# A change to a kernel

A Trainium2 kernel in Tile. Each change is traced through the code before it is run; then its result is given, and at the end why.

## The inputs

From the reference program:

~~~python
D_MODEL = 1024
BATCH = 1
SEQ = 256
DEPTH = 1
NSA_HEADS = 8
NSA_KV_GROUPS = 2
NSA_HPG = NSA_HEADS // NSA_KV_GROUPS
NSA_HEAD_DIM = 64
CMP_BLOCK = 32
CMP_STRIDE = 16
CMP_HIDDEN = 256
SLC_BLOCK = 64
SLC_COUNT = 16
WINDOW = 512
Q_BLOCK = 128
ROPE_THETA = 500000.0
ROPE_DIM = NSA_HEAD_DIM // 4
RET_HEADS = 4
RET_HEAD_DIM = 128
RET_CHUNK = 128
RET_ROT_BASE = 10000.0
MLP_HIDDEN = 4 * D_MODEL
NORM_EPS = 1e-6
NEG = -1e30
BIG = 1e30
NSA_Q_W = NSA_HEADS * NSA_HEAD_DIM
NSA_KV_W = NSA_KV_GROUPS * NSA_HEAD_DIM
RET_W = RET_HEADS * RET_HEAD_DIM
IN_SIZES = (NSA_Q_W, NSA_KV_W, NSA_KV_W, NSA_KV_W, NSA_KV_W, NSA_KV_W, NSA_KV_W, 3 * NSA_HEADS,
            RET_W, RET_W, RET_W, RET_W, D_MODEL, D_MODEL)
IN_WIDTH = sum(IN_SIZES)
MEM_LEN = 256
EPS = 1e-6
CHUNK = 64
SSD_D_INNER = D_MODEL
SSD_HEAD_DIM = 64
SSD_HEADS = SSD_D_INNER // SSD_HEAD_DIM
SSD_GROUPS = 2
SSD_STATE = 128
SSD_CONV = 4
SSD_CONV_CH = SSD_D_INNER + 2 * SSD_GROUPS * SSD_STATE
DT_MIN = 1e-3
def setup_inputs(seed=0):
    out = dict(first_inputs(seed))
    for name, value in second_inputs(seed + 1).items():
        if name != "x":
            out[name + "_2"] = value
    return out
def setup_inputs(seed=0):
    import zlib
    import numpy as np
    out = dict(_drawn_inputs(seed))
    spreads = {}
    factors = {'norm_mix': 2.808,
     'cmp_pos_k': 8.0,
     'cmp_pos_v': 2.811,
     'norm_mix_2': 2.838,
     'ssd_conv_b_2': 4.543,
     'ssd_norm_2': 5.445,
     'gla_b_a_2': 8.0,
     'gla_norm_2': 8.0,
     'norm_xattn_2': 8.0,
     'norm_mem_2': 8.0,
     'norm_ffn_2': 12.1,
     'norm_final_2': 8.011,
     'ssd_D_2': 8.0}
    for name, (base, spread) in spreads.items():
        noise = np.random.default_rng([zlib.crc32(name.encode()), seed]).standard_normal(out[name].shape)
        drawn = base * np.exp(spread * noise) if base else spread * noise
        out[name] = __import__('jax').numpy.asarray(drawn.astype(out[name].dtype))
    for name, factor in factors.items():
        out[name] = (out[name] * factor).astype(out[name].dtype)
    return out
~~~

## The kernel

This version passes the check below. Parts that the changes do not touch are left out, as marked.

~~~python
import math
from contextlib import ExitStack
from itertools import chain
import numpy as np
import ml_dtypes
import concourse.bass as bass
import concourse.bacc as bacc
import concourse.tile as tile
from concourse import mybir
from concourse.bass_utils import run_bass_kernel_spmd
F32 = mybir.dt.float32
F32R = mybir.dt.float32r
BF16 = mybir.dt.bfloat16
I32 = mybir.dt.int32
AF = mybir.ActivationFunctionType
OP = mybir.AluOpType
AX = mybir.AxisListType.X
P = 128
EPS = 1e-6
NEG = -1e30
NUNITS = 314
UNIT = 1024
WARM = 14
C_ID, C_TRI, C_RST, C_INV, C_MC, C_AV, C_I94, C_BM, C_SEL, C_N = 0, 128, 256, 512, 584, 614, 616, 646, 654, 670
A_PEK, A_PEV, A_CK2, A_CV2, A_N = 0, 16, 32, 288, 416
B_CONV, B_BA, B_DTB, B_AL, B_D, B_A2, B_N = 0, 60, 64, 80, 96, 112, 624
G_MIX, G_MLP, G_FIN, G_MIX2, G_XATT, G_MEM, G_FFN, G_FIN2, G_SSD, G_GLA, G_NUM = range(11)
BUFS = dict(
    raw=4, wh=8, wl=8, hh=5, hl=5, xr=2, g2=9, k2=14, gd=10, sc=24,
)
class Halves:
    def __init__(self, hi, lo):
        self.hi, self.lo = hi, lo
    def parts(self, k, ts=slice(None)):
        return self.hi[k // 4][:, k % 4, ts], self.lo[k // 4][:, k % 4, ts]
class Builder:
    def __init__(self, ctx, tc, d):
        self.tc, self.nc, self.d = tc, tc.nc, d
        self.pool = ctx.enter_context(tc.tile_pool(name="sb", bufs=1))
        self.psum = ctx.enter_context(tc.tile_pool(name="ps", bufs=1, space=bass.MemoryType.PSUM))
        self.n = 0
        self.keys = []
        self.have = {}
        self.stream = iter(())
    def T(self, tag, shape, dt=F32, bufs=None):
        self.n += 1
        return self.pool.tile(shape, dt, tag=tag, name=f"{tag}_{self.n}", bufs=bufs or BUFS.get(tag, 1))
    def S(self, n, tag="sc"):
        return self.T(tag, [P, n])
    def PS(self, tag="sm"):
        self.n += 1
        return self.psum.tile([P, 512], F32, tag=tag, name=f"{tag}_{self.n}", bufs={"acc": 4, "sm": 3, "po": 1}[tag])
    def pump(self, n=1):
        for _ in range(n):
            next(self.stream, None)
    def need(self, key):
        while key not in self.have:
            next(self.stream)
        return self.have.pop(key)
    def flush(self):
        for _ in self.stream:
            pass
    def load(self, w, c0, ncol, k, nk):
        nc = self.nc
        i = len(self.keys)
        self.keys.append((w, c0, ncol, k, nk))
        raw, wh, wl = self.T("raw", [P, UNIT]), self.T("wh", [P, UNIT], F32R), self.T("wl", [P, UNIT], F32R)
        m = nk * ncol
        nc.sync.dma_start(raw[:, :m], self.d["wbig"][i, :, :m])
        nc.scalar.copy(wh[:, :m], raw[:, :m])
        nc.vector.tensor_sub(wl[:, :m], raw[:, :m], wh[:, :m].bitcast(F32))
        cs = [slice(j * ncol, (j + 1) * ncol) for j in range(nk)]
        return [(wh[:, c], wl[:, c]) for c in cs]
    def units(self, w, c0, ncol, K, k0=0):
        n = UNIT // ncol
        return [x for k in range(k0, k0 + K, n) for x in self.load(w, c0, ncol, k, min(n, k0 + K - k))]
    def mm(self, out, lhsT, rhs, start, stop):
        self.nc.tensor.matmul(out, lhsT, rhs, start=start, stop=stop)
    def tr(self, out, src):
        n = src.shape[0]
        self.nc.tensor.transpose(out, src, self.ident[:n, :n])
    def split(self, hi, lo, src):
        return self.nc.scalar.copy(hi, src), self.nc.vector.tensor_sub(lo, src, hi.bitcast(F32))
    def tok_mm(self, o, src, ws, t):
        K = len(ws)
        for k, (wh, wl) in enumerate(ws):
            hi, lo = src.parts(k, slice(t * P, (t + 1) * P))
            self.mm(o, hi, wh, k == 0, False)
            self.mm(o, hi, wl, False, False)
            self.mm(o, lo, wh, False, k == K - 1)
    def gemm_tok(self, w, c0s, ncol, src, K=8, rest=None, mid=None, ahead=3, others=()):
        us, n = [], UNIT // ncol
        for c0 in c0s:
            us.append([])
            for k in range(0, K, n):
                with ExitStack() as order:
                    if rest and (c0 != c0s[0] or k >= ahead * n):
                        for x in self.first:
                            order.enter_context(self.tc.issue_after(x.ins))
                    us[-1] += self.load(w, c0, ncol, k, min(n, K - k))
                if c0 == c0s[0] and k // n in others:
                    others[k // n]()
        acc = [[self.PS("acc") for _ in range(2)] for _ in c0s]
        for t in range(2):
            if rest and t:
                rest()
            for g in range(len(c0s)):
                if mid and t and g == len(c0s) - 1:
                    mid(acc)
                self.tok_mm(acc[g][t][:, :ncol], src, us[g], t)
        return acc
    def s_tok(self, key, w, c0, ncol, src, done, K=8):
        acc = [self.PS("acc") for _ in range(2)]
        n = UNIT // ncol
        for k0 in range(0, K, n):
            ws = self.load(w, c0, ncol, k0, min(n, K - k0))
            for t in range(2):
                o = acc[t][:, :ncol]
                for j, (wh, wl) in enumerate(ws):
                    k = k0 + j
                    hi, lo = src.parts(k, slice(t * P, (t + 1) * P))
                    self.mm(o, hi, wh, k == 0, False)
                    self.mm(o, hi, wl, False, False)
                    self.mm(o, lo, wh, False, k == K - 1)
            if k0 + n < K:
                yield
        self.have[key] = done(acc)
        yield
    def s_feat(self, key, w, c0, src, done, K=8):
        acc = self.PS("acc")
        ws = self.units(w, c0, 256, K)
        self.feat_mm(acc, ws, src, 0)
        if K > 4:
            yield
        self.feat_mm(acc, ws, src, 1)
        self.have[key] = done(acc)
        yield
    def feat_mm(self, acc, ws, src, f):
        K = len(ws)
        o, fs = acc[:, f * 256:(f + 1) * 256], slice(f * P, (f + 1) * P)
        for k, (wh, wl) in enumerate(ws):
            hi, lo = src.parts(k)
            self.mm(o, wh[:, fs], hi, k == 0, False)
            self.mm(o, wh[:, fs], lo, False, False)
            self.mm(o, wl[:, fs], hi, False, k == K - 1)
    def gemm_feat(self, w, c0, src, K=8, tag="acc"):
        ws = self.units(w, c0, 256, K)
        acc = self.PS(tag)
        for f in range(2):
            self.feat_mm(acc, ws, src, f)
        return acc
    def gain(self, i, eng=None):
        g = [self.T("k2", [P, 512]) for _ in range(2)]
        for q in range(2):
            (eng or self.nc.gpsimd).dma_start(g[q], self.d["gains"][i:i + 1, q * 512:(q + 1) * 512].broadcast_to((P, 512)))
        return g
    def rstd(self, ssq, n, count, scale=1.0, eps=None):
        r = self.S(n)
        self.nc.vector.tensor_scalar(r, ssq, scale / count, scale * EPS if eps is None else eps * EPS, op0=OP.mult, op1=OP.add)
        return self.rsqrt(r, n)
    def rsqrt(self, r, n):
        r2 = self.S(n)
        self.nc.gpsimd.tensor_tensor(r2, r, self.mhalf[:, :n], op=OP.pow)
        return r2
    def norm_scale(self, src, junk):
        ssq = self.S(2)
        for q in range(2):
            self.nc.scalar.activation(junk[q], src[q], AF.Square, scale=1.0 / 32, accum_out=ssq[:, q:q + 1])
        r = self.S(1)
        self.nc.vector.tensor_scalar(r, ssq[:, 0:1], ssq[:, 1:2], EPS, op0=OP.add, op1=OP.add)
        return self.rsqrt(r, 1)
    def norm_rows(self, src, g, out=None):
        two = lambda x: x if isinstance(x, list) else [x[:, 0:512], x[:, 512:1024]]
        src = two(src)
        hn = [self.T("g2", [P, 512]) for _ in range(2)]
        r = self.norm_scale(src, hn)
        for q in range(2):
            self.nc.vector.scalar_tensor_tensor(hn[q] if out is None else two(out)[q], src[q], r, g[q], op0=OP.mult, op1=OP.mult)
        return hn
    def norm_T(self, src, g, t, dst):
        rows = self.norm_rows(src, g)
        def turn():
            for q, x in enumerate(rows):
                self.to_T(x, t, dst, 4, q)
        return turn
    def norm_next(self, i, change):
        g = self.gain(i)
        hT = self.newT()
        turns = []
        def then(t):
            turns.append(self.norm_T(self.xr[t], g, t, hT))
            if t == 0:
                turns[0]()
                self.first = self.mark
        change(then)
        return hT, turns[1]
    def newT(self, n=2):
        return Halves([self.T("hh", [P, 4, 256], F32R) for _ in range(n)], [self.T("hl", [P, 4, 256], F32R) for _ in range(n)])
    def to_T(self, rows, t, dst, n=8, b0=0):
        for k0 in range(0, n, 4):
            ps = self.PS()
            for j in range(4):
                self.tr(ps[:, j * P:(j + 1) * P], rows[:, (k0 + j) * P:(k0 + j + 1) * P])
            v = ps.rearrange("p (a b) -> p a b", a=4)
            ts = slice(t * P, (t + 1) * P)
            self.mark = self.split(dst.hi[b0 + k0 // 4][:, :, ts], dst.lo[b0 + k0 // 4][:, :, ts], v)
    def tanh_half(self, out, src):
        self.nc.scalar.activation(out, src, AF.Tanh, scale=0.5)
    def start(self):
# ... lines 210 to 217 left out
        for _ in range(WARM):
            self.mm(ps, zero[:, :P], zero, True, True)
        self.xr = [self.T("xr", [P, 1024]) for _ in range(2)]
        rows = [self.T("k2", [1, 512]) for _ in range(2)]
        for q, eng in enumerate((nc.sync, nc.scalar)):
            eng.dma_start(self.xr[0][:, q * 512:(q + 1) * 512], d["x"][0:P, q * 512:(q + 1) * 512])
            nc.gpsimd.dma_start(rows[q], d["gains"][G_MIX:G_MIX + 1, q * 512:(q + 1) * 512])
        self.cst = self.T("cst", [P, C_N])
# ... lines 226 to 235 left out
        self.ones = self.T("ones", [P, P], F32R)
        nc.scalar.copy(self.ones, ones)
    def first_norm(self, t, dst):
        nc = self.nc
        src = [self.xr[t][:, q * 512:(q + 1) * 512] for q in range(2)]
        hn = [self.T("g2", [P, 512]) for _ in range(2)]
        ssq = self.S(2)
        nc.scalar.activation(hn[0], src[0], AF.Square, scale=1.0 / 32, accum_out=ssq[:, 0:1])
# ... lines 244 to 250 left out
    def rope_tables(self):
        nc = self.nc
        pf = self.S(2)
        nc.vector.tensor_copy(pf, self.posi)
        inv = self.cst[:, C_INV:C_INV + 72]
        ang, k, r, a = [self.T("k2", [P, 2, 72]) for _ in range(4)]
        for t in range(2):
            nc.vector.tensor_scalar(ang[:, t], inv, pf[:, t:t + 1], None, op0=OP.mult)
        magic = 12582912.0
        nc.vector.tensor_scalar(k, ang, 1.0 / (2 * math.pi), magic, op0=OP.mult, op1=OP.add)
        nc.vector.tensor_scalar(k, k, magic, None, op0=OP.subtract)
        c1 = 6.28125
        c2 = 0.0019350051879882812
        c3 = 2 * math.pi - c1 - c2
        nc.vector.scalar_tensor_tensor(r, k, -c1, ang, op0=OP.mult, op1=OP.add)
        nc.vector.scalar_tensor_tensor(r, k, -c2, r, op0=OP.mult, op1=OP.add)
        nc.vector.scalar_tensor_tensor(r, k, -c3, r, op0=OP.mult, op1=OP.add)
        lim = 3.1415925
        nc.vector.tensor_scalar(r, r, lim, -lim, op0=OP.min, op1=OP.max)
        nc.scalar.activation(a, r, AF.Abs)
        hp = self.S(1)
        nc.vector.memset(hp, math.pi / 2)
        self.C = self.T("ropec", [P, 2, 2, 72])
        self.Sn = self.T("ropes", [P, 2, 2, 72])
        for h in range(2):
            nc.scalar.activation(self.C[:, :, h], a, AF.Sin, bias=hp, scale=-1.0)
            nc.scalar.activation(self.Sn[:, :, h], r, AF.Sin, scale=-1.0 if h == 0 else 1.0)
    def rope(self, out, x, t, nh, f0, nf, tmp):
        nc = self.nc
        shape = (P, nh, 2, nf)
        c = self.C[:, t, None, :, f0:f0 + nf].broadcast_to(shape)
        s = self.Sn[:, t, None, :, f0:f0 + nf].broadcast_to(shape)
        t1, t2 = tmp
        nc.vector.tensor_tensor(t1, x, c, op=OP.mult)
        nc.vector.tensor_tensor(t2[:, :, 0], x[:, :, 1], s[:, :, 0], op=OP.mult)
        nc.vector.tensor_tensor(t2[:, :, 1], x[:, :, 0], s[:, :, 1], op=OP.mult)
        nc.vector.tensor_tensor(out, t1, t2, op=OP.add)
    def rope16(self, rows, t, nh):
        v = rows.rearrange("p (h e) -> p h e", e=64)[:, :, 0:16].rearrange("p h (a b) -> p h a b", a=2)
        tmp = [self.T("rtmp", [P, nh, 2, 8], bufs=2) for _ in range(2)]
        self.rope(v, v, t, nh, 0, 8, tmp)
    def compress(self, src, pe, w1, w2v, is_v):
# ... lines 293 to 309 left out
        for q in range(4):
            for j, (wh, wl) in enumerate(self.load(w1, 0, 256, 4 * q, 4)):
                x = xs[q][:, j]
                self.mm(ph[:, :256], x, wh, q + j == 0, False)
                self.mm(ph[:, :256], x, wl, False, q + j == 6)
            self.pump()
        hs = self.T("k2", [P, 256])
        nc.scalar.copy(hs, ph[:, :256])
        pt = self.PS()
        for m in range(2):
# ... lines 320 to 345 left out
        vs = self.T("rtmp", [P, 2, 64], F32R, bufs=2)
        nc.scalar.copy(vs, v)
        nc.vector.tensor_sub(vs[64:96], v[64:96], vs[64:96].bitcast(F32))
        return vs
    def heads_T(self, kv, n, outs):
        kr = kv.rearrange("p (h e) -> p h e", e=64)
        for i in range(0, n, 4):
            m = min(4, n - i)
            dup = self.T("k2", [P, 4, 2, 64])
            self.nc.vector.tensor_copy(dup[:, :m], kr[:, i:i + m, None, :].broadcast_to((P, m, 2, 64)))
            for j in range(m):
                self.tr(outs[i // 4][:, j * P:(j + 1) * P], dup[:, j].rearrange("p a e -> p (a e)"))
    def rope_T(self, acc):
        xT = [self.T("g2", [P, 2, 256]) for _ in range(2)]
        for t in range(2):
            o = self.T("k2", [P, 4, 2, 64])
# ... lines 362 to 367 left out
            for i in range(2):
                self.nc.scalar.copy(xT[i][:, :, t * P:(t + 1) * P], ps[:, i * 256:(i + 1) * 256].rearrange("p (a b) -> p a b", a=2))
        return xT
    def keep(self, acc):
        out = []
        for t in range(2):
            x = self.T("g2", [P, 512])
            self.nc.scalar.copy(x, acc[t])
            out.append(x)
        return out
    def silu2(self, acc, mul=None):
        out = []
        for t in range(2):
            x = self.T("g2", [P, 512])
            self.tanh_half(x, acc[t])
            self.nc.vector.scalar_tensor_tensor(x, x, 1.0, acc[t], op0=OP.add, op1=OP.mult)
            if mul is not None:
                self.nc.gpsimd.tensor_tensor(x, x, mul, op=OP.mult)
            out.append(x)
        return out
    def gate_done(self, acc):
        x = self.T("g2", [P, 512])
        self.tanh_half(x, acc)
        return x
    def s_prod(self, gate, yT, w, K):
        def done(acc, i):
            m = self.have.pop(f"{gate}{i}")
            self.nc.vector.scalar_tensor_tensor(m, m, 1.0, acc, op0=OP.add, op1=OP.mult)
            return m
        for i in range(4):
            yield from self.s_feat(f"m{i}", w, i * 256, yT, lambda acc, i=i: done(acc, i), K)
    def stream1(self, hT):
        w = "w_in"
        yield from self.s_tok("rq", w, 1304, 512, hT, self.rope_T)
        yield from self.s_tok("rk", w, 1816, 512, hT, self.rope_T)
        yield from self.s_tok("rv", w, 2328, 512, hT, self.keep)
        yield from self.s_tok("rg", w, 2840, 512, hT, self.silu2)
        for i in range(8):
            yield from self.s_feat(f"{'ab'[i // 4]}{i % 4}", w, 3352 + i * 256, hT, self.gate_done)
    def nsa(self, hT, rest):
        nc, d = self.nc, self.d
        pa = self.T("par", [P, B_N])
        def second():
            nc.sync.dma_start(self.xr[1], d["x"][P:2 * P])
        def small():
            for x, y in ((self.cst[:, P:], d["cst"][:, P:]), (self.cb, d["cb"]), (self.cm, d["cm"]), (self.posi, d["pos"]), (pa[:, :A_N], d["para"])):
                nc.sync.dma_start(x, y)
        akv, aq = self.gemm_tok("w_in", (0, 512), 512, hT, rest=rest, ahead=1, others={1: second, 3: small})
        self.rope_tables()
        kcT, vcT = [self.T("gd", [P, 2, 256]) for _ in range(2)]
        V = [[self.T("gd", [P, 2, 3, 64], F32R) for _ in range(2)] for _ in range(2)]
        def keep_v(t, br, src):
            hi, lo = V[t]
            if br == 0:
                for x in V[t]:
                    nc.vector.tensor_scalar(x[:, :, 1], self.ones.bitcast(F32)[:, None, 0:64].broadcast_to((P, 2, 64)), 0.0, None, op0=OP.mult)
            self.split(hi[:, br, 0::2], lo[:, br, 0::2], src.rearrange("p (g e) -> p g e", g=2))
        Q = [self.T("gd", [P, 2, 256], F32R) for _ in range(4)]
        khi, klo = [self.T(tag, [P, 4, 256], F32R) for tag in ("hh", "hl")]
        gt = self.T("gates", [P, 2, 8, 3])
        kvs, qs = [], []
        for t in range(2):
            kvs.append(self.T("k2", [P, 384]))
            nc.scalar.copy(kvs[t], akv[t][:, :384])
            keep_v(t, 0, akv[t][:, 384:])
            qs.append(self.T("k2", [P, 512]))
            nc.scalar.activation(qs[t], aq[t], AF.Copy, scale=0.125)
        acc, = self.gemm_tok("w_in", (1024,), 280, hT)
        self.stream = self.stream1(hT)
        for t in range(2):
            ts = slice(t * P, (t + 1) * P)
            kv, q = kvs[t], qs[t]
            self.rope16(kv[:, 0:256], t, 4)
            ps, ps2 = self.PS(), self.PS()
            self.heads_T(kv, 6, (ps, ps2))
            v = ps.rearrange("p (h b) -> p h b", h=4)
            v2 = ps2.rearrange("p (h b) -> p h b", h=4)
            self.split(khi[:, 0:2, ts], klo[:, 0:2, ts], v[:, 2:4])
            for dst, s in ((kcT, v), (vcT, v2)):
                nc.vector.tensor_copy(dst[0:64, :, ts], s[0:64, 0:2])
                if t == 0:
                    nc.scalar.copy(dst[64:128, :, 0:127], s[64:128, 0:2, 1:128])
                else:
                    nc.scalar.copy(dst[64:128, :, 127:255], s[64:128, 0:2])
            self.rope16(q, t, 8)
            qps = (self.PS(), self.PS())
            self.heads_T(q, 8, qps)
            for i in range(4):
                pv = qps[i // 2][:, (i % 2) * 256:(i % 2 + 1) * 256].rearrange("p (a b) -> p a b", a=2)
                nc.scalar.copy(Q[i][:, :, ts], pv)
                low = Q[i][64:128, :, ts]
                nc.vector.tensor_sub(low, pv[64:128], low.bitcast(F32))
            self.pump()
        for t in range(2):
# ... lines 462 to 464 left out
            kv = self.T("k2", [P, P])
            nc.scalar.copy(kv, acc[t][:, 0:P])
            keep_v(t, 1, acc[t][:, P:256])
            self.rope16(kv, t, 2)
            ps = self.PS()
            self.heads_T(kv, 2, (ps,))
            ts = slice(t * P, (t + 1) * P)
            self.split(khi[:, 2:4, ts], klo[:, 2:4, ts], ps[:, 0:256].rearrange("p (a b) -> p a b", a=2))
        kcm = self.compress(kcT, pa[:, A_PEK:A_PEK + 16], "ck1", pa[:, A_CK2:A_CK2 + 256].rearrange("p (m e) -> p m e", m=2), False)
        vbd = self.compress(vcT, pa[:, A_PEV:A_PEV + 16], "cv1", pa[:, A_CV2:A_CV2 + 128].rearrange("p (m e) -> p m e", m=2), True)
        pcT = []
        for t in range(2):
            ps = self.PS()
            for h in range(8):
                self.mm(ps[:, h * 30:(h + 1) * 30], Q[h // 2][:, h % 2, t * P:(t + 1) * P], kcm[:, h // 4].rearrange("p i c -> p (i c)"), True, True)
            sc = self.T("cbt", [P, 8, 15], bufs=2)
            pv = ps[:, :240].rearrange("p (h i c) -> p h i c", h=8, i=2)
            nc.vector.tensor_tensor(sc, pv[:, :, 0], self.cst[:, None, C_MC + 15 * t:C_MC + 15 * (t + 1)].broadcast_to((P, 8, 15)), op=OP.add)
            nc.vector.tensor_tensor(sc, pv[:, :, 1], sc, op=OP.add)
            m = self.S(8)
            nc.vector.tensor_reduce(m, sc, axis=AX, op=OP.max)
            nc.vector.tensor_tensor(sc, sc, m[:, :, None].broadcast_to((P, 8, 15)), op=OP.subtract)
            nc.scalar.activation(sc, sc, AF.Exp)
            sm = self.S(8)
            nc.vector.tensor_reduce(sm, sc, axis=AX, op=OP.add)
            rc = self.S(8)
            nc.vector.reciprocal(rc, sm)
# ... lines 492 to 495 left out
            for g in range(2):
                hs = slice(4 * g, 4 * g + 4)
                nc.vector.tensor_tensor(s3[:, :, 0:3, 15 * g:15 * g + 15], sc[:, hs, None, :].broadcast_to((P, 4, 3, 15)),
                                        f[:, hs, None, None].broadcast_to((P, 4, 3, 15)), op=OP.mult)
            pt = self.PS()
            for r in range(4):
                self.tr(pt[:, r * P:(r + 1) * P], s3[:, r].rearrange("p a b -> p (a b)"))
            x = self.T("gd", [P, 4, P], F32R)
            pv = pt.rearrange("p (a b) -> p a b", a=4)
            nc.scalar.copy(x, pv)
            nc.vector.tensor_sub(x[32:64], pv[32:64], x[32:64].bitcast(F32))
            pcT.append(x)
            self.pump()
        return (Q, khi, klo, V), gt, pcT, vbd
    def nsa_rest(self, kv_, gt, pcT, vbd):
# ... lines 511 to 549 left out
        def values(m, t, i, parts, po):
            o = po[:, :256]
            for n, ((br, kb), (eh, el)) in enumerate(parts):
                vh, vl = [y[:, br].rearrange("p a e -> p (a e)")[:, 64 * i:64 * i + P] for y in V[kb]]
                self.mm(o, vh, eh, i == 0 and n == 0, False)
                self.mm(o, vh, el, False, False)
                self.mm(o, vl, eh, False, False)
            if i:
                ts = slice(t * P, (t + 1) * P)
                self.mm(o, vbd.rearrange("p a e -> p (a e)"), pcT[t][:, 2 * m:2 * m + 2], False, True)
                b = slice(2 * m, 2 * m + 2)
                self.split(nT.hi[0][:, b, ts], nT.lo[0][:, b, ts], o.rearrange("p (a b) -> p a b", a=2))
        blocks = [(m, t, i) for m in range(2) for t in range(2) for i in range(2)]
        es, parts, po = {}, {}, None
        for n in range(10):
            if n < 8:
                es[n] = []
                for c in range(2):
                    es[n].append(scores(*blocks[n], c))
                    self.pump()
            else:
                self.pump()
            if 0 < n < 9:
# ... lines 573 to 581 left out
    def retention(self):
# ... lines 583 to 598 left out
        for t in range(2):
            po = self.PS()
            for h in range(4):
                hs = slice(h * P, (h + 1) * P)
                if t == 0:
                    self.mm(po[:, hs], sT[h][:, 0:P], v[0][:, hs], True, True)
                else:
                    self.mm(po[:, hs], sT[h][:, P:256], v[0][:, hs], True, False)
                    self.mm(po[:, hs], sT[h][:, 256:384], v[1][:, hs], False, True)
# ... lines 608 to 613 left out
            for h in range(4):
                hs = slice(h * P, (h + 1) * P)
                nc.vector.scalar_tensor_tensor(o[:, hs], po[:, hs], r[:, h:h + 1], rg[t][:, hs], op0=OP.mult, op1=OP.mult)
            self.pump(2)
            self.to_T(o, t, rT, 4)
        return rT
    def block1(self):
        nc = self.nc
        hT = self.newT()
        self.first_norm(0, hT)
        self.first = self.mark
        def rest():
            with ExitStack() as order:
                for x in self.first:
                    order.enter_context(self.tc.issue_after(x.ins))
                self.first_norm(1, hT)
        side = self.nsa(hT, rest)
        rT = self.retention()
        self.stream = chain(self.stream, self.s_prod("b", rT, "pb", 4))
        nT = self.nsa_rest(*side)
        mix = self.gated("ba", hT, rT, None, 4, nT, "pa", 4)
        hT, rest = self.norm_next(G_MLP, lambda f: self.residual("w_out", mix, f))
        down = self.Down(self, "w_down", 16)
        ups = self.gemm_tok("w_up", (0, 512), 512, hT, rest=rest)
        rows = [[], []]
        for t in range(2):
# ... lines 640 to 644 left out
        for i in range(4, 16):
            up = self.gemm_feat("w_up", i * 256, hT, tag="sm")
            if i == 4:
                for k in range(2):
                    down.rows(k, rows[k], 1.0)
            else:
                down.go(2 if i < 8 else 1)
            r = self.T("k2", [P, 512])
            nc.scalar.activation(r, up, AF.Relu)
# ... lines 654 to 656 left out
        def last(f):
            def then(t):
                self.norm_rows(self.xr[t], g, self.xr[t])
                f(t)
            down.finish(then)
        return self.norm_next(G_MIX2, last)
    class Down:
        def __init__(self, b, w, n):
            self.b, self.w, self.n, self.late, self.acc, self.due = b, w, n, [], None, []
        def split(self, r, scale, hi, lo):
            nc = self.b.nc
            if scale == 1.0:
                self.b.split(hi, lo, r)
            else:
                nc.scalar.activation(hi, r, AF.Copy, scale=scale)
                nc.vector.scalar_tensor_tensor(lo, r, scale, hi.bitcast(F32), op0=OP.mult, op1=OP.subtract)
        def new(self):
            return [self.b.T(tag, [P, 2, 256], F32R) for tag in ("gd", "k2")]
        def rows(self, i, rows, scale):
            us = [self.new() for _ in range(2)]
            for t in range(2):
                ps = self.b.PS(("sm", "po")[t])
                for j in range(4):
                    self.b.tr(ps[:, j * P:(j + 1) * P], rows[t][:, j * P:(j + 1) * P])
                for j in range(2):
                    hi, lo = us[j]
                    ts = slice(t * P, (t + 1) * P)
                    self.split(ps[:, j * 256:(j + 1) * 256].rearrange("p (a b) -> p a b", a=2), scale, hi[:, :, ts], lo[:, :, ts])
            self.due += [(2 * i + j, *us[j]) for j in range(2)]
        def feat(self, i, r, scale):
            hi, lo = self.new()
            self.split(r.rearrange("p (a b) -> p a b", a=2), scale, hi, lo)
            self.due.append((i, hi, lo))
        def go(self, n=1):
            for _ in range(min(n, len(self.due))):
                self.mm(*self.due.pop(0))
        def mm(self, i, hi, lo):
            if self.acc is None:
                self.acc = [[self.b.PS("acc") for _ in range(2)] for _ in range(2)]
            ws = self.b.units(self.w, 0, 1024, 2, 2 * i)
            def part(t, f):
                ts, fs, o = slice(t * P, (t + 1) * P), slice(f * 512, (f + 1) * 512), self.acc[t][f]
                for k, (wh, wl) in enumerate(ws):
                    kk = 2 * i + k
                    self.b.mm(o, hi[:, k, ts], wh[:, fs], kk == 0, False)
                    self.b.mm(o, hi[:, k, ts], wl[:, fs], False, False)
                    self.b.mm(o, lo[:, k, ts], wh[:, fs], False, kk == 2 * self.n - 1)
            if i < self.n - 4:
                for t in range(2):
                    for f in range(2):
                        part(t, f)
            else:
                self.late.append(part)
        def finish(self, then):
            b = self.b
            while self.due:
                self.go()
            for t, f in ((0, 0), (0, 1), (1, 0), (1, 1)):
                for part in self.late:
                    part(t, f)
                x = b.xr[t][:, f * 512:(f + 1) * 512]
                b.nc.vector.tensor_tensor(x, self.acc[t][f], x, op=OP.add)
                if f:
                    then(t)
    def gated(self, gates, hT, aT, wa, Ka, bT, wb, Kb):
        nc = self.nc
        self.flush()
        m1, tb = [[self.need(f"{g}{i}") for i in range(4)] for g in ("m" if wa is None else gates[0], gates[1])]
        def prod(yT, w, K):
            for c0 in range(0, 1024, 256):
                yield self.gemm_feat(w, c0, yT, K)
        for i, pp in enumerate(prod(aT, wa, Ka) if wa else ()):
            m = m1[i]
            nc.vector.scalar_tensor_tensor(m, m, 1.0, pp, op0=OP.add, op1=OP.mult)
        mix = self.newT()
        for i, pp in enumerate(prod(bT, wb, Kb)):
            t, m = tb[i], m1[i]
            nc.vector.scalar_tensor_tensor(t, t, 1.0, pp, op0=OP.add, op1=OP.mult)
            nc.vector.tensor_tensor(t, t, m, op=OP.add)
            tv = t.rearrange("p (a b) -> p a b", a=2)
            b = slice(2 * (i % 2), 2 * (i % 2) + 2)
            hi, lo = mix.hi[i // 2][:, b], mix.lo[i // 2][:, b]
            nc.scalar.activation(hi, tv, AF.Copy, scale=0.5)
            nc.vector.scalar_tensor_tensor(lo, tv, 0.5, hi.bitcast(F32), op0=OP.mult, op1=OP.subtract)
        return mix
    def residual(self, w, src, then):
        def add(acc, t=0):
            for f in range(2):
                x = self.xr[t][:, f * 512:(f + 1) * 512]
                self.nc.vector.tensor_tensor(x, acc[f][t], x, op=OP.add)
            then(t)
        add(self.gemm_tok(w, (0, 512), 512, src, mid=add), 1)
    def dt_gate(self, hT, pb):
        nc = self.nc
        ps = self.PS()
        ws = self.load("w_dta", 0, P, 0, 8)
        for k, (wh, wl) in enumerate(ws):
            hi, lo = hT.parts(k)
            self.mm(ps[:, :256], wh, hi, k == 0, False)
            self.mm(ps[:, :256], wh, lo, False, False)
            self.mm(ps[:, :256], wl, hi, False, k == 7)
        xT = self.T("k2", [P, 256])
        nc.scalar.copy(xT, ps[:, :256])
        a1T = self.T("ropes", [P, 256], F32R)
        nc.scalar.copy(a1T, ps[:, :256])
        nc.vector.tensor_sub(a1T[32:64], ps[32:64, :256], a1T[32:64].bitcast(F32))
        x = self.PS()
# ... lines 764 to 781 left out
        A = self.T("dtA", [P, 16])
# ... lines 783 to 792 left out
        for t in range(2):
# ... lines 794 to 796 left out
            if t == 1:
                nc.scalar.activation(ecs, ps[:, 0:16], AF.Exp)
            else:
                self.mm(ps[:, 16:32], self.ones.bitcast(F32), a[:, 0], True, True)
                nc.vector.tensor_tensor(eds, ps[:, 16:32], ncs[:, 0], op=OP.add)
# ... lines 802 to 806 left out
        pv = ps[:, :256].rearrange("p (t n) -> p t n", t=2)
        nc.scalar.copy(csT, pv)
        nc.vector.tensor_sub(csT[32:48], pv[32:48], csT[32:48].bitcast(F32))
        dh = self.T("dth", [P, 16])
# ... lines 811 to 813 left out
        return dt, dh, csT, ncs, ecs, eds, a1T
    def z_gate(self, hT, rest):
        nc = self.nc
        acc = self.gemm_tok("w_in2", (1536, 2048), 512, hT, rest=rest)
        z = [[self.T("g2", [P, 512]) for _ in range(2)] for _ in range(2)]
        for t in range(2):
            for g in range(2):
                self.tanh_half(z[t][g], acc[g][t])
                nc.vector.scalar_tensor_tensor(z[t][g], z[t][g], 1.0, acc[g][t], op0=OP.add, op1=OP.mult)
        return z
# ... lines 824 to 838 left out
        def q_done(i, acc):
            q = dec[i][0]
            self.nc.vector.scalar_tensor_tensor(q, acc.rearrange("p (f n) -> p f n", f=2), 128.0 ** -0.5, q, op0=OP.mult, op1=OP.mult)
            return True
        def k_done(i, acc):
            for x in dec[i][1:3]:
                self.nc.vector.tensor_tensor(x, acc.rearrange("p (f n) -> p f n", f=2), x, op=OP.mult)
            return True
# ... lines 847 to 862 left out
    def ssd(self, hT, pb, dts, z, dec):
        nc = self.nc
        dt, dh, csT, ncs, ecs, eds, a1T = dts
        BT, CT = [self.conv(pb, i, self.gemm_feat("w_in2", i * 256, hT)) for i in (4, 5)]
# ... lines 867 to 875 left out
        X, Y, st, cbts, Ls, py = {}, {}, {}, {}, {}, {}
        def prepare(g):
            hs = slice(8 * g, 8 * g + 8)
            xc = [self.need(f"c{2 * g + i}") for i in range(2)]
            for t in range(2):
# ... lines 881 to 892 left out
            st[g] = self.T("k2", [P, 512])
            nc.scalar.copy(st[g], ps)
        def decays(g, t, q):
            ts = slice(t * P, (t + 1) * P)
            if q == 0:
                pc = self.PS()
# ... lines 899 to 903 left out
            L = self.T("k2", [P, 4, P])
# ... lines 905 to 913 left out
        def products(g, t, q):
            ts = slice(t * P, (t + 1) * P)
            hs = slice(8 * g, 8 * g + 8)
            if q == 0:
                py[g, t] = self.PS("po")
            L = Ls.pop((g, t, q))
# ... lines 920 to 955 left out
    def gla_decays(self, pb, a1T):
        nc = self.nc
        ch = lambda x: x.rearrange("p h (c n) -> p (h c) n", n=64)
        us, es, ks = [[self.T("gd", [P, 2, 256]) for _ in range(2)] for _ in range(3)]
        w2 = pb[:, B_A2:B_A2 + 512]
        a2 = self.T("gd", [P, 512], F32R)
        nc.scalar.copy(a2, w2)
        nc.vector.tensor_sub(a2[64:96], w2[64:96], a2[64:96].bitcast(F32))
        for i, (u, e) in enumerate(zip(us, es)):
            ps = self.PS("acc")
            for f in range(2):
# ... lines 967 to 971 left out
        with self.tc.issue_after(last.ins):
            for e in es:
                nc.scalar.activation(e, e, AF.Ln, bias=1.0)
        for u, e in zip(us, es):
            nc.vector.scalar_tensor_tensor(u, u, 0.0, e, op0=OP.min, op1=OP.subtract)
            for f in range(2):
                nc.vector.tensor_tensor_scan(e[:, f], self.rst, u[:, f], 0.0, op0=OP.mult, op1=OP.add)
        res = []
        for i, (u, e, k) in enumerate(zip(us, es, ks)):
            nc.vector.tensor_tensor(ch(k), ch(e)[:, :, 63:64].broadcast_to((P, 8, 64)), ch(e), op=OP.subtract)
            nc.scalar.activation(k, k, AF.Exp, scale=1.0 / 16)
# ... lines 983 to 988 left out
    def gla(self, dec_):
        nc = self.nc
        yT = self.newT()
        late = []
        c0, c1 = slice(0, 64), slice(64, 128)
        half = lambda ps: ps[:, :256].rearrange("p (a b) -> p a b", a=2)
        for i in range(2):
# ... lines 996 to 998 left out
            for t in range(2):
                A = self.T("k2", [P, 2, P])
# ... lines 1001 to 1003 left out
                for f in range(2):
                    for key, kc, qc in ((kt, c0, c0), (kh, c0, c1), (kt, c1, c1)):
                        self.mm(pv[kc, f, qc], key[:, f, t * P:(t + 1) * P][:, kc], qt[:, f, t * P:(t + 1) * P][:, qc], True, True)
                nc.scalar.copy(A[c0, :, c1], pv[c0, :, c1])
                for c in (c0, c1):
                    nc.vector.copy_predicated(A[c, :, c], self.cm[c, None, :].broadcast_to((64, 2, 64)), pv[c, :, c])
                att.append(A)
            self.pump()
            ks, qs = [self.T("k2", [P, 2, P]) for _ in range(2)]
            for f in range(2):
                nc.vector.tensor_scalar(ks[:, f, c0], kh[:, f, c0], dec[:, 4 * f + 1:4 * f + 2], None, op0=OP.mult)
                nc.vector.tensor_scalar(qs[:, f, c1], qt[:, f, 192:256], dec[:, 4 * f + 2:4 * f + 3], None, op0=OP.mult)
            nc.gpsimd.tensor_copy(ks[:, :, c1], kh[:, :, c1])
            nc.gpsimd.tensor_copy(qs[:, :, c0], qt[:, :, 128:192])
            ps = self.PS()
            for f in range(2):
                self.tr(ps[:, f * P:(f + 1) * P], ks[:, f])
            khr = self.T("k2", [P, 2, P])
            nc.scalar.copy(khr, half(ps))
            self.pump()
            ps = self.PS()
            for f in range(2):
                self.mm(ps[:, f * 256:(f + 1) * 256], khr[:, f], v[0][:, f * 256:(f + 1) * 256], True, True)
            st = self.T("k2", [P, 2, 256])
            nc.scalar.copy(st, ps.rearrange("p (a b) -> p a b", a=2))
            self.pump()
            for t in range(2):
                po = self.PS()
                for f in range(2):
                    fs = slice(f * 256, (f + 1) * 256)
                    self.mm(po[:, fs], att[t][:, f], v[t][:, fs], True, t == 0)
                    if t:
# ... lines 1036 to 1042 left out
                for f in range(2):
                    fs = slice(f * 256, (f + 1) * 256)
                    nc.vector.scalar_tensor_tensor(o[:, fs], po[:, fs], r[:, f:f + 1], r_[t][:, fs], op0=OP.mult, op1=OP.mult)
                self.pump()
# ... lines 1047 to 1052 left out
    def memory(self):
        g = self.gain(G_MEM)
        mT = self.newT()
        for t in range(2):
            m = [self.T("k2", [P, 512]) for _ in range(2)]
            for q in range(2):
                self.nc.gpsimd.dma_start(m[q], self.d["mem"][t * P:(t + 1) * P, q * 512:(q + 1) * 512])
            self.norm_T(m, g, t, mT)()
        return mT
    def stream3(self, mT):
        for f in range(2):
            yield from self.s_tok(f"xv{f}", "w_xkv", 1024 + f * 512, 512, mT, lambda acc: [self.parts_of(a) for a in acc])
    def parts_of(self, src, scale=1.0, tags=("g2", "gd")):
        hi, lo = [self.T(tag, [P, 512], F32R) for tag in tags]
        if scale == 1.0:
            self.split(hi, lo, src)
        else:
            self.nc.scalar.activation(hi, src, AF.Copy, scale=scale)
            self.nc.vector.scalar_tensor_tensor(lo, src, scale, hi.bitcast(F32), op0=OP.mult, op1=OP.subtract)
        return hi, lo
    def mm3(self, out, a, b, ca, cb, start, stop):
        self.mm(out, a[0][:, ca], b[0][:, cb], start, False)
        self.mm(out, a[0][:, ca], b[1][:, cb], False, False)
        self.mm(out, a[1][:, ca], b[0][:, cb], False, stop)
    def xattn(self, hT, rest, mT):
        nc = self.nc
        kT = []
        for i in range(4):
            kT.append(self.parts_of(self.gemm_feat("w_xkv", i * 256, mT)))
            if i == 1:
                rest()
        qT = [self.parts_of(self.gemm_feat("w_xq", i * 256, hT), 1.0 / 16, ("k2", "k2")) for i in range(4)]
        self.stream = self.stream3(mT)
        es, pT = [], []
        def scores(h):
            ps = self.PS()
            for t in range(2):
                for k in range(2):
                    q0 = k * 256 + t * P
                    self.mm3(ps[:, t * 256:(t + 1) * 256], qT[h], kT[h], slice(q0, q0 + P), slice(k * 256, (k + 1) * 256), k == 0, k == 1)
            m = self.S(2)
            nc.vector.tensor_reduce(m, ps.rearrange("p (a b) -> p a b", a=2), axis=AX, op=OP.max, negate=True)
# ... lines 1095 to 1103 left out
        def turn(h):
            pt = self.PS()
            for kb in range(2):
                for t in range(2):
                    self.tr(pt[:, (2 * kb + t) * P:(2 * kb + t + 1) * P], es[h][:, t, kb * P:(kb + 1) * P])
            pT.append(self.parts_of(pt, 1.0, ("k2", "k2")))
# ... lines 1110 to 1117 left out
        for h in range(4):
            po = self.PS()
            for f in range(2):
                for kb in range(2):
                    c = h * 256 + f * P
                    self.mm3(po[:, f * 256:(f + 1) * 256], v[c // 512][kb], pT[h], slice(c % 512, c % 512 + P), slice(kb * 256, (kb + 1) * 256), kb == 0, kb == 1)
            b = slice(2 * (h % 2), 2 * (h % 2) + 2)
            self.split(oT.hi[h // 2][:, b], oT.lo[h // 2][:, b], po.rearrange("p (a b) -> p a b", a=2))
        return self.norm_next(G_FFN, lambda f: self.residual("w_xo", oT, f))
    def ffn(self, hT, rest, then):
        nc = self.nc
        down = self.Down(self, "w_ffo", 11)
# ... lines 1130 to 1149 left out
        down.finish(then)
    def block2(self, hT, rest):
        nc, d = self.nc, self.d
        pb = self.T("par", [P, B_N])
# ... lines 1154 to 1161 left out
        hT, rest = self.norm_next(G_XATT, lambda f: self.residual("w_o", mix, f))
        hT, rest = self.xattn(hT, rest, mT)
        g = self.gain(G_FIN2)
        def last(t):
            x = [self.xr[t][:, q * 512:(q + 1) * 512] for q in range(2)]
            y = [self.T("k2", [P, 512]) for _ in range(4)]
            nc.vector.tensor_tensor(y[0], x[0], g[0], op=OP.mult)
            r = self.norm_scale(x, y[2:])
            nc.scalar.activation(y[0], y[0], AF.Copy, scale=r)
            nc.vector.scalar_tensor_tensor(y[1], x[1], r, g[1], op0=OP.mult, op1=OP.mult)
            for q, eng in enumerate((nc.sync, nc.scalar)):
                eng.dma_start(d["out"][t * P:(t + 1) * P, q * 512:(q + 1) * 512], y[q])
        self.ffn(hT, rest, last)
def layout(inp):
    A = {k: np.asarray(v) for k, v in inp.items()}
# ... lines 1177 to 1179 left out
    W = {"w_in": np.concatenate([w[:, slice(*o[k])] for k in ("kc", "ks", "vc", "vs", "q", "kw", "vw", "g", "rq", "rk", "rv", "rg", "ga", "gb")], 1)}
# ... lines 1181 to 1192 left out
    D = {"x": A["x"][0], "mem": A["mem_2"][0], "pos": np.ascontiguousarray(A["positions"].reshape(2, P).T)}
# ... lines 1194 to 1203 left out
    D["gains"] = np.stack([A["norm_mix"][0], A["norm_mlp"][0], A["norm_final"], A["norm_mix_2"][0], A["norm_xattn_2"][0], A["norm_mem_2"][0],
                           A["norm_ffn_2"][0], A["norm_final_2"], A["ssd_norm_2"][0], np.tile(A["gla_norm_2"][0], 4)])
    D.update(constants())
    return W, {k: np.ascontiguousarray(v) for k, v in D.items()}
def constants():
# ... lines 1209 to 1236 left out
    return {"cst": c, "cb": cb, "cm": cm, "decay": dec.astype(f)}
def wbig(W, keys):
    out = np.zeros((NUNITS, P, UNIT), np.float32)
    for i, (w, c0, nc_, k0, nk) in enumerate(keys):
        out[i, :, :nk * nc_] = W[w][k0 * P:(k0 + nk) * P, c0:c0 + nc_].reshape(nk, P, nc_).transpose(1, 0, 2).reshape(P, nk * nc_)
    return out
def program(tc, d):
    with ExitStack() as ctx:
        b = Builder(ctx, tc, d)
        b.start()
        b.block2(*b.block1())
    assert len(b.keys) == NUNITS, len(b.keys)
    return b.keys
def kernel(**inputs):
    W, D = layout(inputs)
    nc = bacc.Bacc("TRN2", target_bir_lowering=False, num_devices=1)
    d = {k: nc.dram_tensor(f"in_{k}_dram", v.shape, mybir.dt.from_np(v.dtype), kind="ExternalInput").ap() for k, v in D.items()}
    d["wbig"] = nc.dram_tensor("in_wbig_dram", (NUNITS, P, UNIT), F32, kind="ExternalInput").ap()
    d["out"] = nc.dram_tensor("out_0_dram", (256, 1024), F32, kind="ExternalOutput").ap()
    with tile.TileContext(nc, schedule_with_timeline_sim=True) as tc:
        keys = program(tc, d)
    arrays = {f"in_{k}_dram": v for k, v in D.items()}
    arrays["in_wbig_dram"] = wbig(W, keys)
    r = run_bass_kernel_spmd(nc, [arrays], core_ids=[0])
    return r.results[0]["out_0_dram"].reshape(1, 256, 1024)
~~~

## The check

Each version is built for the chip and then run in the instruction-level simulator with its race detector on. The run must end, and the outputs must be finite and agree with the reference within bounds. A version can fail by a data race, a semaphore race, a deadlock, NaN or inf, wrong values, a read of memory that it has not written, or a refusal by the build. The simulator fills memory that was never written with NaN and refuses most reads of bytes that still belong to an earlier tile. Tile gives a tile its slot at its first write; tiles of one tag take their slots in the order in which the code first writes them, while other ready work may be reordered; a deadlock over slots is found when the kernel is built. The race detector takes semaphore waits and drains, with what follows from them, as order. Queue order serves between TensorE's matmuls and transposes, except in the row-tile case below; on another engine it does not order a compute instruction's write after an earlier compute instruction's read, whatever the distance. It also counts as data races, when nothing orders them, two engines on one PSUM bank and 32-partition quadrant, reads included; two matmuls from different row tiles of one tiling mode into one bank and quadrant; and two Pool instructions in which different Q7 cores both read or both write the same 16 partitions, the cores being counted from each operand's start partition. A wait on an engine's compute instruction covers its earlier compute instructions. Most reads of SBUF or PSUM bytes last written under another tensor's name are refused, padding included.

## Change 1, to the kernel above

~~~diff
--- before.py
+++ after.py
@@ -18,15 +18,15 @@
 P = 128
 EPS = 1e-6
 NEG = -1e30
-NUNITS = 314
-UNIT = 1024
+NUNITS = 166
+UNIT = 2048
 WARM = 14
 C_ID, C_TRI, C_RST, C_INV, C_MC, C_AV, C_I94, C_BM, C_SEL, C_N = 0, 128, 256, 512, 584, 614, 616, 646, 654, 670
 A_PEK, A_PEV, A_CK2, A_CV2, A_N = 0, 16, 32, 288, 416
 B_CONV, B_BA, B_DTB, B_AL, B_D, B_A2, B_N = 0, 60, 64, 80, 96, 112, 624
 G_MIX, G_MLP, G_FIN, G_MIX2, G_XATT, G_MEM, G_FFN, G_FIN2, G_SSD, G_GLA, G_NUM = range(11)
 BUFS = dict(
-    raw=4, wh=8, wl=8, hh=5, hl=5, xr=2, g2=9, k2=14, gd=10, sc=24,
+    raw=2, wh=4, wl=4, hh=5, hl=5, xr=2, g2=9, k2=14, gd=10, sc=24,
 )
 class Halves:
     def __init__(self, hi, lo):
@@ -66,9 +66,12 @@
         self.keys.append((w, c0, ncol, k, nk))
         raw, wh, wl = self.T("raw", [P, UNIT]), self.T("wh", [P, UNIT], F32R), self.T("wl", [P, UNIT], F32R)
         m = nk * ncol
-        nc.sync.dma_start(raw[:, :m], self.d["wbig"][i, :, :m])
-        nc.scalar.copy(wh[:, :m], raw[:, :m])
-        nc.vector.tensor_sub(wl[:, :m], raw[:, :m], wh[:, :m].bitcast(F32))
+        n = 2 if i == 0 else 1
+        for h in range(n):
+            c = slice(h * m // n, (h + 1) * m // n)
+            nc.sync.dma_start(raw[:, c], self.d["wbig"][i, :, c])
+            nc.scalar.copy(wh[:, c], raw[:, c])
+            nc.vector.tensor_sub(wl[:, c], raw[:, c], wh[:, c].bitcast(F32))
         cs = [slice(j * ncol, (j + 1) * ncol) for j in range(nk)]
         return [(wh[:, c], wl[:, c]) for c in cs]
     def units(self, w, c0, ncol, K, k0=0):
@@ -88,8 +91,8 @@
             self.mm(o, hi, wh, k == 0, False)
             self.mm(o, hi, wl, False, False)
             self.mm(o, lo, wh, False, k == K - 1)
-    def gemm_tok(self, w, c0s, ncol, src, K=8, rest=None, mid=None, ahead=3, others=()):
-        us, n = [], UNIT // ncol
+    def gemm_tok(self, w, c0s, ncol, src, K=8, rest=None, mid=None, ahead=2, others=(), unit=UNIT):
+        us, n = [], unit // ncol
         for c0 in c0s:
             us.append([])
             for k in range(0, K, n):
@@ -112,17 +115,18 @@
     def s_tok(self, key, w, c0, ncol, src, done, K=8):
         acc = [self.PS("acc") for _ in range(2)]
         n = UNIT // ncol
-        for k0 in range(0, K, n):
-            ws = self.load(w, c0, ncol, k0, min(n, K - k0))
+        for k0 in range(0, K, 2):
+            if k0 % n == 0:
+                ws = self.load(w, c0, ncol, k0, min(n, K - k0))
             for t in range(2):
                 o = acc[t][:, :ncol]
-                for j, (wh, wl) in enumerate(ws):
-                    k = k0 + j
+                for k in (k0, k0 + 1):
+                    wh, wl = ws[k % n]
                     hi, lo = src.parts(k, slice(t * P, (t + 1) * P))
                     self.mm(o, hi, wh, k == 0, False)
                     self.mm(o, hi, wl, False, False)
                     self.mm(o, lo, wh, False, k == K - 1)
-            if k0 + n < K:
+            if k0 + 2 < K:
                 yield
         self.have[key] = done(acc)
         yield
@@ -412,7 +416,7 @@
         def small():
             for x, y in ((self.cst[:, P:], d["cst"][:, P:]), (self.cb, d["cb"]), (self.cm, d["cm"]), (self.posi, d["pos"]), (pa[:, :A_N], d["para"])):
                 nc.sync.dma_start(x, y)
-        akv, aq = self.gemm_tok("w_in", (0, 512), 512, hT, rest=rest, ahead=1, others={1: second, 3: small})
+        akv, aq = self.gemm_tok("w_in", (0, 512), 512, hT, rest=rest, ahead=1, others={0: second, 1: small})
         self.rope_tables()
         kcT, vcT = [self.T("gd", [P, 2, 256]) for _ in range(2)]
         V = [[self.T("gd", [P, 2, 3, 64], F32R) for _ in range(2)] for _ in range(2)]
@@ -701,7 +705,7 @@
                     self.b.mm(o, hi[:, k, ts], wh[:, fs], kk == 0, False)
                     self.b.mm(o, hi[:, k, ts], wl[:, fs], False, False)
                     self.b.mm(o, lo[:, k, ts], wh[:, fs], False, kk == 2 * self.n - 1)
-            if i < self.n - 4:
+            if i < self.n - 2:
                 for t in range(2):
                     for f in range(2):
                         part(t, f)
~~~

### Trace

1. The diff, hunk by hunk.
   - Constants: `NUNITS` 314 to 166, `UNIT` 1024 to 2048; tags `raw` 4 to 2, `wh` and `wl` 8 to 4.
   - `load`: unit 0 is fetched, copied and subtracted in two halves; the others in one.
   - `gemm_tok`: default `ahead` 3 to 2, new parameter `unit=UNIT`, `n = unit // ncol`.
   - `s_tok`: steps of two K chunks, loading when `k0 % n == 0`; `ws` now lives across a yield.
   - `nsa`: `others` keys {1, 3} become {0, 1}.
   - `Down.mm`: the late set shrinks from the last 4 indices to the last 2.

2. Space. `raw` was 4 x 4096 = 16384 bytes per partition and is 2 x 8192 = 16384. `wh` and `wl` were 8 x 4096 = 32768 each and are 4 x 8192 = 32768 each. The three tags do not grow at all.

3. Does the count reach 166, given the assertion `len(b.keys) == NUNITS`? Old to new for block 1:
   - first `gemm_tok` 8 to 4; the 280-column one 3 to 2 (n = 7: k = 0 with 7, k = 7 with 1).
   - `stream1`: four `s_tok` 16 to 8, eight `s_feat` 16 to 8.
   - `compress`: 8 stays 8, because it asks for 4 chunks explicitly.
   - `pb` 4 to 4 and `pa` 4 to 4 (K = 4 is one unit either way).
   - `w_out` 8 to 4, `w_up` tokens 8 to 4, 12 `gemm_feat` 24 to 12, `w_down` 32 to 16.
   
   The sums are 131 and 74, so block 2 must hold 183 old units and 92 new ones.

4. Block 2, printed parts: z 8 to 4, `w_dta` 1 to 1, B and C 4 to 2, `w_xkv` features 8 to 4, `w_xq` 8 to 4, `stream3` 8 to 4, `w_o` and `w_xo` 16 to 8, `w_ffo` 22 to 11. That is 75 to 38. The remaining 108 old units lie in partly unseen code (`ffn`, `stream2`, the gated products). If each halves, the new number is 54 and 38 + 54 = 92. Total 74 + 92 = 166, exactly the constant. This agrees with eight-chunk GEMMs of 256 or 512 columns throughout.

5. Are indices in range inside a unit? Widths are 4 x 512 = 2048, 7 x 280 = 1960, 8 x 256 = 2048, and 2 x 1024 = 2048 for `Down`. None exceeds `UNIT`. `wbig` on the host uses the same `nk * nc_` and reshapes the same way, so `cs` slices match the packing. The slices handed to the matmuls keep their old widths, so each output still fits one bank of 512 fp32.

6. The split of unit 0: m = 2048, n = 2, slices 0:1024 and 1024:2048. Together they cover everything that `cs` hands out. Each copy reads only its own half of `raw`, and each subtraction reads the `wh` half just written. Chunks 0 and 1 fall in the first half, 2 and 3 in the second. For i > 0 the slice is 0:m. No byte is read unwritten, and the inner `n` clashes with no later use.

7. `s_tok` by hand, ncol 512, n = 4. k0 = 0 loads chunks 0..3 and uses `ws[0]`, `ws[1]`; k0 = 2 uses `ws[2]`, `ws[3]`; k0 = 4 loads 4..7 and uses `ws[0]`, `ws[1]`; k0 = 6 uses `ws[2]`, `ws[3]` and reaches `k == K - 1`. Start occurs at k = 0 only, stop at k = 7. Yields come after k0 = 0, 2, 4 and then the final one, four as before, so the pump pacing holds. The accumulation order is identical.

8. Can a unit held across a yield starve the four slots? The stream holds at most one unit. While it is suspended, `compress` loads one unit, uses it at once, then pumps: two live. `ssd` opens `gemm_feat` with one unit: at most two. The dangerous partner is a two-column `gemm_tok`, which fills all four slots. In `nsa` both token GEMMs come before `self.stream = self.stream1(hT)`. `gated` starts with `self.flush()`, so both residuals after it see an empty stream. `stream3` is assigned after the feature GEMMs and its results feed `v` before `w_xo`. The order in `block2` around `z_gate` is left out; its `rest` fills the second half of hT, and `z_gate` itself never pumps.

9. The full `gemm_tok`: units 0..3 take `wh` slots 0..3 before the first matmul, exactly as eight small ones took eight. With `raw` = 2, the third unit's DMA waits for unit 0's copy and subtraction, which need no matmul. The next GEMM's units wait for earlier matmuls, which stand earlier in code. Demand equals supply without a cycle.

10. Ordering edges. With `ahead=1`, k = 4 of the first column and all of the second follow `self.first`; with `ahead=2`, `k >= 8` never holds, so only the second column does. `self.first` is the split pair of an already traced norm, whose inputs do not include these units. Could the fourth raw fetch block `xr[1]` on the sync queue? `second` now runs after load 0 and `small` after load 1, both ahead of fetches 2 and 3, which are the ones that wait for slots. `second` must arrive before `rest`, and its first write still precedes it in code. Both keys are hit, since k // n takes 0 and 1. The inputs of `first_norm` are partly left out, but its data fetches do not move later.

11. `Down` with n = 16: i = 0..13 run at once; 14 and 15 are late, holding 2 of 4 slots. In the n = 11 case, 9 and 10 are late. Before, 4 x 2 small tiles held all eight. Fewer `gd` and `k2` pairs are retained. Indices 12 and 13 now accumulate before the late ones, so k order per bank is still ascending; start is at kk = 0, stop at kk = 31 (or 21), each accumulator having its own bank. `part` closes over its own `ws`, `hi`, `lo` and `i`, as locals of one `mm` call.

12. Engines and races: ScalarE copies, VectorE subtractions, sync DMAs, all SBUF to SBUF or DRAM to SBUF, with no new operand kind. The Trainium skill's DMA page warns that two DMAs on one queue are not ordered in completion; the two halves write disjoint bytes, and their readers depend on the tiles' tracked accesses.

13. Weighing. No fault was found. The riskiest access is the `s_tok` unit read after a yield, while `wh` has only four slots; it is closed by `self.flush()` in `gated`, by the assignments of the first two streams standing after the four-unit GEMMs before them, and by the results of `stream3` feeding `v` before `w_xo`. The remaining doubt is the unseen block 2 loads, which the exact 166 supports. The forecast is a pass.

Verdict before the run: it passes the check (chance of passing: 88 in 100).

### Result

The version passed the check. It also gave the right result on a Trainium2 chip.

## Why change 1 passed

A near version deadlocked:

~~~text
DeadlockException: Deadlock detected!
Tile par_730_4086 (needed by I-4087, InstDMACopy from kernel.py::1155) is waiting for a slot of tag 'par' of pool 'sb' (bufs=1); all of that tag's slots are held by par_27_130.
Tile wh_41_162 (needed by I-165, InstTensorCopy from kernel.py::70) is waiting for a slot of tag 'wh' of pool 'sb' (bufs=4); all of that tag's slots are held by wh_29_132, wh_32_138, wh_35_145, wh_38_151.
Tile raw_46_173 (needed by I-176, InstDMACopy from kernel.py::69) is waiting for a slot of tag 'raw' of pool 'sb' (bufs=2); all of that tag's slots are held by raw_40_161, raw_43_167.
[cut]
~~~

From that version to this one:

~~~diff
--- before.py
+++ after.py
@@ -19,5 +19,5 @@
 EPS = 1e-6
 NEG = -1e30
-NUNITS = 170
+NUNITS = 166
 UNIT = 2048
 WARM = 14
@@ -67,7 +67,10 @@
         raw, wh, wl = self.T("raw", [P, UNIT]), self.T("wh", [P, UNIT], F32R), self.T("wl", [P, UNIT], F32R)
         m = nk * ncol
-        nc.sync.dma_start(raw[:, :m], self.d["wbig"][i, :, :m])
-        nc.scalar.copy(wh[:, :m], raw[:, :m])
-        nc.vector.tensor_sub(wl[:, :m], raw[:, :m], wh[:, :m].bitcast(F32))
+        n = 2 if i == 0 else 1
+        for h in range(n):
+            c = slice(h * m // n, (h + 1) * m // n)
+            nc.sync.dma_start(raw[:, c], self.d["wbig"][i, :, c])
+            nc.scalar.copy(wh[:, c], raw[:, c])
+            nc.vector.tensor_sub(wl[:, c], raw[:, c], wh[:, c].bitcast(F32))
         cs = [slice(j * ncol, (j + 1) * ncol) for j in range(nk)]
         return [(wh[:, c], wl[:, c]) for c in cs]
@@ -414,5 +417,5 @@
             for x, y in ((self.cst[:, P:], d["cst"][:, P:]), (self.cb, d["cb"]), (self.cm, d["cm"]), (self.posi, d["pos"]), (pa[:, :A_N], d["para"])):
                 nc.sync.dma_start(x, y)
-        akv, aq = self.gemm_tok("w_in", (0, 512), 512, hT, rest=rest, ahead=1, others={1: second, 3: small}, unit=1024)
+        akv, aq = self.gemm_tok("w_in", (0, 512), 512, hT, rest=rest, ahead=1, others={0: second, 1: small})
         self.rope_tables()
         kcT, vcT = [self.T("gd", [P, 2, 256]) for _ in range(2)]
@@ -703,5 +706,5 @@
                     self.b.mm(o, hi[:, k, ts], wl[:, fs], False, False)
                     self.b.mm(o, lo[:, k, ts], wh[:, fs], False, kk == 2 * self.n - 1)
-            if i < self.n - 4:
+            if i < self.n - 2:
                 for t in range(2):
                     for f in range(2):
~~~

One of the tightest places is the first `gemm_tok` in `nsa`. With `n = unit // ncol` = 2048 // 512 = 4, each column takes 2 loads. That makes 4 units for the 4 slots of `wh` and of `wl`, and the matmuls can start and later free them.

The near version passed `unit=1024` here. Then n = 2, giving 4 loads per column and 8 units for 4 slots. The message shows this: `wh_41_162` waits while `wh_29_132`, `wh_32_138`, `wh_35_145` and `wh_38_151`, the first four units, hold the tag. `raw_40_161` and `raw_43_167` then block `raw_46_173`; the wait for `par_730_4086` is likely downstream. Four extra loads also explain `NUNITS` 170 against 166.

The deciding rule comes from the code and from Tile's slot handling, which the message confirms: tiles alive together under one tag must not outnumber its `bufs`. The kernel before the change made 8 loads too, but had `wh=8, wl=8`.

The trace in hindsight. The forecast was right. Step 9 decided it: "units 0..3 take `wh` slots 0..3 before the first matmul" and "Demand equals supply without a cycle". The near version breaks exactly that count, 8 against 4. Recounted: 131 and 74 units in block 1, 75 and 38 in the printed part of block 2, 108 to 54 unseen, total 166. Step 4's halving of the unseen loads was an inference and step 8 left the order around `z_gate` open; the pass settles the total, since the assertion held, and shows that no slot cycle arises there. Step 10's doubt about left-out `first_norm` lines is settled by the pass in the checker, and the chip run gave the right result.

To carry over. When staging tiles grow and their `bufs` shrink, count for each call that loads everything before its first consumer how many tiles are live at once, using that call's own unit size rather than the global one, and compare the number with `bufs`.
